# A change to a kernel

A Trainium2 kernel in Tile. Each change is traced through the code before it is run; then its result is given, and at the end why.

## The inputs

From the reference program:

~~~python
D_MODEL = 1024
BATCH = 1
SEQ = 512
DEPTH = 1
GRID_W = 64
CTX_LEN = 256
N_MIX_GROUPS = 4
D_GROUP = D_MODEL // N_MIX_GROUPS
D_MIX = N_MIX_GROUPS * D_GROUP
A_HEADS = 4
A_QK = 32
A_V = D_GROUP // A_HEADS
Q_BLOCK = 128
ROPE_BASE = 10000.0
B_HEADS = 4
B_DIM = D_GROUP // B_HEADS
WIN_R = 8
WIN_C = 16
POOL_SIZES = (2, 4, 8, 16)
POOL_CH = D_GROUP // len(POOL_SIZES)
HY_CH = D_GROUP
HY_ORDER = 2
HY_SHORT = 3
HY_BANDS = 16
HY_EMB = 1 + 2 * HY_BANDS
HY_HIDDEN = 64
HY_SIN_FREQ = 1.0
HY_MIN_DECAY = math.log(1e-2) / 1.5
HY_MAX_DECAY = math.log(1e-2) / 0.3
D_IN = 2 * A_HEADS * 2 * A_QK + A_HEADS * A_V + 3 * B_HEADS * B_DIM + D_GROUP + (HY_ORDER + 1) * HY_CH
N_EXPERTS = 16
N_EXPERT_GROUPS = 4
TOPK_GROUPS = 1
TOP_K = 2
D_EXPERT = 512
EPS = 1e-6
kernel_name = 'hybrid_diffusion_parallel_heads_moe'
F32 = jnp.float32
_drawn_inputs = setup_inputs
def setup_inputs(seed: int = 0) -> dict:
    key = jax.random.key(seed)
    ks = iter(jax.random.split(key, 40))
    def nrm(shape, s):
        return s * jax.random.normal(next(ks), shape, F32)
    return {
        'x': nrm((BATCH, SEQ, D_MODEL), 1.0),
        'c': nrm((BATCH, D_MODEL), 1.0),
        'ctx': nrm((BATCH, CTX_LEN, D_MODEL), 1.0),
        'c_ctx': nrm((D_MODEL,), 1.0),
        'norm1_g': 1.0 + nrm((DEPTH, D_MODEL), 0.1),
        'norm2_g': 1.0 + nrm((DEPTH, D_MODEL), 0.1),
        'ada_w': nrm((DEPTH, D_MODEL, 6 * D_MODEL), 0.5 * D_MODEL ** -0.5),
        'ada_b': nrm((DEPTH, 6 * D_MODEL), 0.02),
        'w_in': nrm((DEPTH, D_MODEL, D_IN), D_MODEL ** -0.5),
        'w_out': nrm((DEPTH, D_MIX, D_MODEL), D_MIX ** -0.5),
        'a_lambda': nrm((DEPTH, 4, A_QK), 0.1),
        'a_subln_g': 1.0 + nrm((DEPTH, A_V), 0.1),
        'b_rpb': nrm((DEPTH, B_HEADS, 2 * WIN_R - 1, 2 * WIN_C - 1), 0.1),
        'pool_w': nrm((DEPTH, len(POOL_SIZES), POOL_CH, POOL_CH), POOL_CH ** -0.5),
        'pool_scale': 1.0 + nrm((DEPTH, D_GROUP), 0.1),
        'hy_short_w': nrm((DEPTH, HY_SHORT, (HY_ORDER + 1) * HY_CH), 0.5),
        'hy_short_b': nrm((DEPTH, (HY_ORDER + 1) * HY_CH), 0.02),
        'hy_f_w1': nrm((DEPTH, HY_EMB, HY_HIDDEN), HY_EMB ** -0.5),
        'hy_f_b1': nrm((DEPTH, HY_HIDDEN), 0.1),
        'hy_f_w2': nrm((DEPTH, HY_HIDDEN, HY_HIDDEN), HY_HIDDEN ** -0.5),
        'hy_f_b2': nrm((DEPTH, HY_HIDDEN), 0.1),
        'hy_f_w3': nrm((DEPTH, HY_HIDDEN, HY_ORDER * 2 * HY_CH), HY_HIDDEN ** -0.5),
        'hy_f_b3': nrm((DEPTH, HY_ORDER * 2 * HY_CH), 0.1),
        'hy_skip': nrm((DEPTH, HY_ORDER, HY_CH), 0.5),
        'router_w': nrm((D_MODEL, N_EXPERTS), D_MODEL ** -0.5),
        'router_b': nrm((N_EXPERTS,), 0.01),
        'moe_w1': nrm((DEPTH, N_EXPERTS, D_MODEL, D_EXPERT), D_MODEL ** -0.5),
        'moe_w3': nrm((DEPTH, N_EXPERTS, D_MODEL, D_EXPERT), D_MODEL ** -0.5),
        'moe_w2': nrm((DEPTH, N_EXPERTS, D_EXPERT, D_MODEL), D_EXPERT ** -0.5),
        'final_g': 1.0 + nrm((D_MODEL,), 0.1),
    }
def setup_inputs(seed=0):
    import zlib
    import numpy as np
    out = dict(_drawn_inputs(seed))
    spreads = {}
    factors = {'a_lambda': 8.0, 'b_rpb': 32.416, 'a_subln_g': 3.203, 'pool_scale': 3.227}
    for name, (base, spread) in spreads.items():
        noise = np.random.default_rng([zlib.crc32(name.encode()), seed]).standard_normal(out[name].shape)
        drawn = base * np.exp(spread * noise) if base else spread * noise
        out[name] = jnp.asarray(drawn.astype(out[name].dtype))
    for name, factor in factors.items():
        out[name] = (out[name] * factor).astype(out[name].dtype)
    return out
~~~

## The kernel

This version passes the check below. Parts that the changes do not touch are left out, as marked.

~~~python
import math
from contextlib import ExitStack
import concourse.bass as bass
import concourse.tile as tile
from concourse import mybir
from concourse._compat import with_exitstack
F32 = mybir.dt.float32
F32R = mybir.dt.float32r
I32 = mybir.dt.int32
AF = mybir.ActivationFunctionType
ALU = mybir.AluOpType
AX = mybir.AxisListType
PSUM = bass.MemoryType.PSUM
# ... lines 14 to 41 left out
def tile_hybrid_block(ctx, tc, ins, out):
    nc = tc.nc
    V, A, G, T, SY = nc.vector, nc.scalar, nc.gpsimd, nc.tensor, nc.sync
    def open_pool(name, side=None, space=None):
        st = ExitStack()
        kw = {"space": space} if space is not None else {"reuse_waits": "tile"}
        if side is not None:
            kw["side"] = side
        return st.enter_context(tc.tile_pool(name=name, bufs=1, **kw)), st
    def classes(pool, *sizes):
        def get(shape, dt, name, bufs=None):
            n = 4 * math.prod(shape[1:])
            for size, cnt in sizes:
                if n <= size:
                    return pool.tile(shape, dt, tag=f"c{size}", name=name, bufs=cnt)
            raise ValueError(name)
        return get
    def f(ap):
        return ap.bitcast(F32)
    def split(hi, lo, src, eng=None):
        A.copy(hi, src)
        (eng or V).tensor_sub(lo, src, f(hi))
    def mm3(ps, a, b, start, stop):
        T.matmul(ps, a[0], b[0], start=start, stop=False)
        T.matmul(ps, a[0], b[1], start=False, stop=False)
        T.matmul(ps, a[1], b[0], start=False, stop=stop)
# ... lines 68 to 71 left out
    wsp, _s = open_pool("wsp", "left")
    ctx.enter_context(_s)
    dr = ctx.enter_context(tc.tile_pool(name="dr", bufs=1, space=DRAM))
    NRAW, NWH = 2, 2
    class Weights:
# ... lines 77 to 86 left out
        def split(self, upto):
            for i in range(len(self.hi), min(upto, len(self.srcs))):
                self.load(i + 1)
                if not self.srcs[i][1]:
                    self.hi[i] = None
                    continue
                hi = wsp.tile([128, 2048], F32R, tag="wh", name="wh", bufs=NWH)
                lo = wsp.tile([128, 2048], F32R, tag="wl", name="wl", bufs=NWH)
                if len(self.srcs[i]) > 2:
                    self.srcs[i][2](self.raw[i])
                split(hi, lo, self.raw[i], self.srcs[i][1])
                self.hi[i] = [hi, lo]
# ... lines 99 to 101 left out
        def get(self, i):
            self.load(i + 1 + self.ahead)
            self.split(i + 1)
            if self.hi[i] is None:
                return self.raw[i]
            return self.hi[i]
    def behind(ins, first, sync=True):
        kind = mybir.DependencyClass.Sync if sync else mybir.DependencyClass.NoSync
        tc.add_manual_dep(ins.ins, first.ins.name, mybir.DependencyInfo(kind, mybir.DependencyReason.DATA),
                          reason="load order")
# ... lines 112 to 180 left out
        A.activation(dst, ssq, AF.Sqrt, scale=1.0 / n, bias=epsb)
        V.reciprocal(dst, dst)
    def load_x(src, nt, first=None):
        xs = []
        for j in range(nt):
# ... lines 186 to 189 left out
            xs.append(t)
        return xs
    def norm_x(xs):
        nt = len(xs)
        rs = t1.tile([128, nt], F32, name=f"rs{nt}")
        for j in range(nt):
            s1 = t1.tile([128, 1024], F32, tag="xsq", name="xsq", bufs=1)
# ... lines 197 to 216 left out
    def sine(dst, p, bias):
        u = fw([64, 512], F32, "su")
        k = fw([64, 512], F32, "sk")
        V.tensor_scalar(u, p, bias, None, op0=ALU.add)
        V.tensor_scalar(k, u, TWO_PI_INV, MAGIC, op0=ALU.mult, op1=ALU.add)
        V.tensor_scalar(k, k, MAGIC, None, op0=ALU.subtract)
# ... lines 223 to 226 left out
        A.activation(dst, u, AF.Sin)
    def filters():
        p = xbank("f1", (64, 512))
        T.matmul(p, w1s, zt, start=True, stop=True)
# ... lines 231 to 235 left out
        T.matmul(p, w2s[:, 0:64], h1, start=True, stop=True)
# ... lines 237 to 240 left out
        for n in range(2):
            hh = fw([128, 4, 2, 256], F32, "hh")
            sqs = fw([128, 2, 256], F32, "sqs")
            for j in range(4):
                p = xbank("f3")
                T.matmul(p, h2[:, j * 128:(j + 1) * 128], w3s[:, n * 512:(n + 1) * 512], start=True, stop=True)
# ... lines 247 to 252 left out
                if n == 0 and j in (1, 2):
                    for q in range(2):
                        behind(G.dma_start(dftf[j - 1][q], ins["dftf"][:, j - 1, q]), W1.ld[LD_D])
# ... lines 256 to 258 left out
            for nm, op in (("s", ALU.add), ("d", ALU.subtract)):
                t = fw([128, 4, 256], F32, "hsd")
                (G if nm == "s" else V).tensor_tensor(t, hh[:, :, 0, :], hh[:, :, 1, :], op=op)
                split(hsp[nm][0], hsp[nm][1], t)
            yield 1
            ss = xbank("ss", (128, 256))
            for dd in range(2):
                T.matmul(ss, ones, sqs[:, dd, :], start=(dd == 0), stop=(dd == 1))
# ... lines 267 to 270 left out
            for ft in range(2):
                fwd = dftf[ft]
                pk = []
                for m in range(4):
                    p = xbank("fk", (128, 256))
# ... lines 276 to 279 left out
                    if m % 2 == 0:
                        t2 = fw([128, 2, 256], F32, "fk")
                        pk.append(t2)
# ... lines 283 to 295 left out
    split(s4[:, :, 0:2], s4[:, :, 2:4], sl)
    pm = pst.tile([128, 16, 4], F32, tag="t", name="pm", bufs=4)
# ... lines 298 to 300 left out
    def ada1():
        for c in range(8):
            t = W1.next()
            w = [hslot(c % 3 * 2 + q, [128, 2048], f"ad{q}") for q in range(2)]
            A.copy(w[0], t)
            for eng, cs_ in ((V, slice(0, ADC[c])), (G, slice(ADC[c], 2048))):
                if cs_.start < cs_.stop:
                    eng.tensor_sub(w[1][:, cs_], t[:, cs_], f(w[0][:, cs_]))
            wv = [t_.rearrange("p (k n) -> p k n", k=8) for t_ in w]
            p = jbank("ad", (4, 256))
            for k in range(8):
                for q in range(2):
                    T.matmul(p, s4[:, k, :], wv[q][:, k, :], start=(k == 0 and q == 0), stop=(k == 7 and q == 1))
            r = t1.tile([4, 256], F32, tag="adr", name="adr", bufs=1)
            A.copy(r, p)
            for m in range(2):
                T.transpose(pm[:, c * 2 + m, :], r[:, m * 128:(m + 1) * 128], ident[0:4, 0:4])
# ... lines 318 to 322 left out
    def modulate(xs, vi):
        nt = len(xs)
        n = nt * 128
        for k in range(8):
            p = tbank("xt")
            for j in range(nt):
                T.transpose(p[:, j * 128:(j + 1) * 128], xs[j][:, k * 128:(k + 1) * 128], ident)
            hf = t1.tile([128, 512], F32, tag="hf", name="hf", bufs=2)
            if vi == 0:
                hi, lo = hT[0][k // 4][:, k % 4, :], hT[1][k // 4][:, k % 4, :]
            else:
                hi, lo = hC[0][:, k, :], hC[1][:, k, :]
            A.activation(hi, p[:, :n], AF.Identity, scale=m1[:, k, vi:vi + 1], bias=md[:, k, vi:vi + 1])
            V.tensor_scalar(hf[:, :n], p[:, :n], m1[:, k, vi:vi + 1], md[:, k, vi:vi + 1], op0=ALU.mult, op1=ALU.add)
            (G if k % 2 else V).tensor_sub(lo, hf[:, :n], f(hi))
# ... lines 338 to 346 left out
    W1.split(9)
# ... lines 348 to 351 left out
    def ada_acc(get, i):
        acc = get([128, 1024], F32, "acc") if get else htp.tile([128, 1024], F32, tag="acc", name="acc", bufs=1)
# ... lines 354 to 361 left out
    def ada_fin(i, acc):
        for q in range(2):
            p = jbank("mr", (1, 512))
            T.matmul(p, ones[:, 0:1], acc[:, q * 512:(q + 1) * 512], start=True, stop=True)
            V.tensor_copy(acc[0:1, q * 512:(q + 1) * 512], p)
        A.dma_start(rowd[i:i + 1, :], acc[0:1, :])
        if i in (1, 2):
            p = jbank("rcol", (128, 8))
            for k in range(8):
                T.transpose(p[:, k:k + 1], acc[0:1, k * 128:(k + 1) * 128], ident[0:1, 0:1])
# ... lines 372 to 376 left out
    srcs, at = [(ins["w_in"][GS[0]], G)], {GS[0]: 0}
    for g, nx in zip(GS, GS[1:] + (None,)):
        if nx is not None:
            at[nx] = len(srcs)
            srcs.append((ins["w_in"][nx], G))
        ada_at[g] = [ada_seq.pop(0) for _ in range(ADA_N.get(g, 0))]
        for i, c in ada_at[g]:
            at[i, c] = len(srcs)
            srcs.append((ins["ada2"][i, c], None))
    rest = [(i, c) for i, c in ada_seq]
    for i, c in rest:
        at[i, c] = len(srcs)
        srcs.append((ins["ada2"][i, c], None))
# ... lines 390 to 404 left out
    def mid(g, get):
        k = GS.index(g) + 1
        flush()
        if k < len(GS):
            W2.split(at[GS[k]] + 1)
        for i, c in ada_at[g]:
# ... lines 411 to 414 left out
            if c == 3:
                fins.append((i, acc_of[i]))
# ... lines 417 to 419 left out
    def proj_T(g, with_ctx, use, get=None):
        w = proj_w(g)
        for m in range(2):
            pl = jbank("pl")
            for k in range(8):
                mm3(pl, [t[:, k, m * 128:(m + 1) * 128] for t in w], [hT[q][k // 4][:, k % 4, :] for q in range(2)],
# ... lines 426 to 436 left out
            if m == 0:
                if g == 9:
                    W2.split(1)
                else:
                    mid(g, get)
            use(m, pl, pc)
# ... lines 443 to 456 left out
    def put_mix(get, kt_, src):
        if kt_ // 2 in mixt:
            m = mixt[kt_ // 2]
            split(m[:, 0, kt_ % 2], m[:, 1, kt_ % 2], src)
            return
        put.append(kt_)
        t = get([128, 2, 512], F32R, "mx")
        split(t[:, 0], t[:, 1], src)
# ... lines 465 to 473 left out
    def short_conv(u, g, m, pl):
        hb = pw([128, 512], F32, "hb")
        A.copy(hb.rearrange("p (r c) -> p c r", r=8), pl.rearrange("p (c r) -> p c r", r=8))
        ct = g * 2 + m
        A.activation(u, hb, AF.Identity, scale=shw[:, 6 + ct:7 + ct], bias=shb[:, ct:ct + 1])
# ... lines 479 to 481 left out
    def tr_time(u):
        p = sbank("ut")
        uu = u.rearrange("p (s q) -> p s q", q=2)
        for j in range(4):
            T.transpose(p[:, j * 128:(j + 1) * 128], uu[:, (j % 2) * 128:(j % 2) * 128 + 128, j // 2], ident)
        return p.rearrange("p (j c) -> p j c", j=4)
    def use_v(m, pl, pc):
        u = pw([128, 512], F32, "hu")
        short_conv(u, 2, m, pl)
        p = tr_time(u)
        split(vt[:, 0, :, m * 128:(m + 1) * 128], vt[:, 1, :, m * 128:(m + 1) * 128], p)
    def use_x1(m, pl, pc):
        u = pw([128, 512], F32, "hu")
        short_conv(u, 0, m, pl)
        p = tr_time(u)
        A.copy(x1T[:, :, m * 128:(m + 1) * 128], p)
    def use_x2(m, pl, pc):
        short_conv(x2c[:, m, :], 1, m, pl)
# ... lines 500 to 504 left out
    def spectra(n, src, ys, n0, n1):
        for ft in range(2):
# ... lines 507 to 511 left out
            for par, pp in ((0, pe), (1, po)):
                for cs in range(2):
                    for st in range(2):
                        mm3(pp[:, cs * 256:(cs + 1) * 256],
                            [w[:, st, cs * 2 + par, :] for w in fwd],
                            [src[:, q, par * 2 + st, :] for q in range(2)], st == 0, st == 1)
            es = hw([128, 512], F32, "es")
            A.copy(es, pe)
# ... lines 520 to 543 left out
            split(y[:, 0], y[:, 1], t)
            ys.append(y)
            if ft == 1:
                yield n1 - n1 // 2
    def hyconv():
        ys = []
        yield from spectra(0, vt, ys, 4, 8)
        zt2 = hw([128, 2, 4, 256], F32R, "zt2")
        for par in range(2):
            p = xbank("pz")
            gi = dfti[par]
            for st in range(2):
                for ft in range(2):
                    for cs in range(2):
                        mm3(p[:, st * 256:(st + 1) * 256],
                            [gi[q][:, ft, cs, st * 128:(st + 1) * 128] for q in range(2)],
                            [ys[ft][:, q, par * 2 + cs, :] for q in range(2)],
                            ft == 0 and cs == 0, ft == 1 and cs == 1)
            z = hw([128, 2, 256], F32, "zz")
            V.tensor_mul(z, p.rearrange("p (s c) -> p s c", s=2), x1T[:, par * 2:par * 2 + 2, :])
            split(zt2[:, 0, par * 2:par * 2 + 2, :], zt2[:, 1, par * 2:par * 2 + 2, :], z)
            yield 1 if par == 0 else 4
        ys = []
        yield from spectra(1, zt2, ys, 4, 8)
        for m in range(2):
            p = xbank("py")
            for par in range(2):
                for ft in range(2):
                    for cs in range(2):
                        mm3(p[:, par * 256:(par + 1) * 256],
                            [ys[ft][:, q, par * 2 + cs, m * 128:(m + 1) * 128] for q in range(2)],
                            [dfti[par][q][:, ft, cs, :] for q in range(2)],
                            ft == 0 and cs == 0, ft == 1 and cs == 1)
# ... lines 577 to 592 left out
    def use_aqk(dst, rope, scale=1.0):
        def use(m, pl, pc):
            q = pw([128, 512], F32, "aq")
            A.activation(q, pl, AF.Copy, scale=scale)
            p = sbank("rp")
            T.matmul(p, rotp, q, start=True, stop=True)
# ... lines 599 to 603 left out
            split(qs[:, 0, :512], qs[:, 1, :512], q)
            n = 512
            if pc is not None:
                split(qs[:, 0, 512:], qs[:, 1, 512:], pc)
                n = 768
            for i in range(2):
                SY.dma_start(dst[i, m * 128:(m + 1) * 128, :], f(qs[:, i, :n]))
        return use
    def put_v(dst, get):
        def use(j, p):
            t = get([128, 256], F32, "bvs")
            (A.copy if j % 2 else V.tensor_copy)(t, p)
            SY.dma_start(dst[j * 128:(j + 1) * 128, :], t)
# ... lines 617 to 633 left out
    gb["g1"] = rb_.tile([128, 1024], F32, tag="gb", name="g1b", bufs=1)
# ... lines 635 to 640 left out
    def attnA():
        avs = aw([128, 6, 256], F32, "av")
        SY.dma_start(avs, avd.rearrange("(j p) c -> p j c", p=128))
        tiles = [(h, qt) for h in range(4) for qt in range(4)]
        qk, ss, st = {}, {}, {}
        def load(h):
            qs = aw([96, 2, 512], F32R, "qst")
            ks = aw([96, 2, 768], F32R, "kst")
            for cmp in range(2):
                r0 = h * 64 + cmp * 32
                for i, (qi, ki) in enumerate(((0, 0), (1, 0), (0, 1))):
# ... lines 652 to 654 left out
        def scores(h, qt, cmp):
            qs, ks = qk[h]
            s = pss.tile([128, 1024], F32, tag="s", name="s", bufs=2)
            q = qs[:, cmp, qt * 128:(qt + 1) * 128]
            T.matmul(s[:, 0:512], q, ks[:, cmp, 0:512], start=True, stop=True)
            T.matmul(s[:, 512:768], q, ks[:, cmp, 512:768], start=True, stop=True)
            ss[h, qt, cmp] = s
        def av(h, qp, aT):
            po = xbank("poA", (128, 256))
            for c in range(6):
                T.matmul(po, avs[:, c, (h // 2) * 128:(h // 2 + 1) * 128], aT[:, c, :], start=(c == 0), stop=(c == 5))
            rr = slice((h % 2) * 64, (h % 2) * 64 + 64)
            A.copy(st["os"][rr, qp * 256:(qp + 1) * 256], po[rr, :])
        def soft(ti, h, qt):
            if qt == 0 and h + 1 < 4:
                load(h + 1)
            ml = cst.tile([128, 4], F32, tag="ml", name="ml", bufs=6)
# ... lines 672 to 688 left out
        def outp(h, qt):
# ... lines 690 to 696 left out
            for g in range(2):
                n = 4 if g == 0 else 2
                p = xbank("tA", (128, n * 128))
                for i in range(n):
                    c = g * 4 + i
                    T.transpose(p[:, i * 128:(i + 1) * 128], a[:, c * 128:(c + 1) * 128], ident)
                (A.copy if g == 0 else V.tensor_copy)(aT[:, g * 4:g * 4 + n, qq * 128:qq * 128 + 128],
# ... lines 704 to 709 left out
            if qt == 3 and h % 2 == 1:
# ... lines 711 to 715 left out
                T.matmul(p, bone, o2, start=True, stop=True)
# ... lines 717 to 726 left out
        for ti, (h, qt) in enumerate(tiles):
# ... lines 728 to 733 left out
    def spill_b(m, shape, name, dst):
        if m == 0:
            near[name] = rb_.tile(shape, F32R, tag="rb", name=name + "0", bufs=NRB)
            return near[name], lambda: None
        t = pw(shape, F32R, name)
        return t, lambda: A.dma_start(dst, f(t[:]))
    def use_bk(m, pl, pc):
        t, put = spill_b(m, [128, 2, 768], "bk", bkd)
        split(t[:, 0, :512], t[:, 1, :512], pl)
        split(t[:, 0, 512:], t[:, 1, 512:], pc)
        put()
    def use_bq(m, pl, pc):
        q = pw([128, 512], F32, "bq")
        A.activation(q, pl, AF.Copy, scale=-0.125)
        t, put = spill_b(m, [128, 2, 512], "bq", bqd)
        split(t[:, 0], t[:, 1], q)
# ... lines 750 to 755 left out
    def use_pool(m, pl, pc):
# ... lines 757 to 760 left out
        A.copy(ub[:, PAD:PAD + 512].rearrange("p (r c) -> p c r", r=8), pl.rearrange("p (c r) -> p c r", r=8))
# ... lines 762 to 776 left out
        def fin():
            p = jbank("pp")
            T.matmul(p, pwt[:, m, :], sm, start=True, stop=True)
# ... lines 780 to 783 left out
        late.append(fin)
# ... lines 785 to 788 left out
    def projB():
        yield from proj_T(4, True, use_bk, pw)
        yield from proj_T(6, False, use_pool, pw)
        for i, _ in enumerate(proj_N(5, put_v(bvd, pw), pw)):
# ... lines 793 to 801 left out
    def attnB():
# ... lines 803 to 807 left out
        for g in range(2):
            mixt[g] = rel["r2"].tile([128, 2, 2, 512], F32R, tag="r2", name=f"mix{g}", bufs=NR2)
# ... lines 810 to 813 left out
        def bw(shape, dt, name, n):
            return bp_.tile(shape, dt, tag=name, name=name, bufs=n)
# ... lines 816 to 820 left out
        tiles = [(h, qt) for h in range(4) for qt in range(4)]
        ld, sB, st = {}, {}, {}
        def load(hp):
# ... lines 824 to 830 left out
            cs_ = slice(hp * 128, hp * 128 + 128)
            SY.dma_start(bv, bvd[:, cs_].rearrange("(j p) c -> p j c", p=128))
            SY.dma_start(bvx, bvd[64:448, cs_].rearrange("(j p) c -> p j c", p=128))
# ... lines 834 to 838 left out
        def scores(h, qt):
            bq, bk, _, _ = ld[h // 2]
            rr = slice((h % 2) * 64, (h % 2) * 64 + 64)
# ... lines 842 to 851 left out
        for ti, (h, qt) in enumerate(tiles):
# ... lines 853 to 862 left out
            ml = cst.tile([128, 4], F32, tag="ml", name="ml", bufs=6)
            V.tensor_sub(e[:, :256], p[:, :256], bias[:, qt, :])
            A.copy(e[:, 256:], p[:, 256:])
# ... lines 866 to 873 left out
            if rest and ti >= R0 and ti % RK == 0:
# ... lines 875 to 878 left out
                if not rest:
                    fins.append((i, acc_of[i]))
# ... lines 881 to 885 left out
            for i in range(4):
                T.transpose(p[:, i * 128:(i + 1) * 128], e[:, i * 128:(i + 1) * 128], ident)
            (A.copy if ti % 2 else V.tensor_copy)(eT[:, :, qq * 128:qq * 128 + 128],
                                                  p.rearrange("p (c q) -> p c q", q=128))
            if qq == 1:
# ... lines 891 to 893 left out
                for i in range(2):
                    T.matmul(po, bv[:, 4 + i, :], eT[:, 2 + i, :], start=(i == 0), stop=False)
                for q2 in range(2):
                    qt_ = qp * 2 + q2
                    for i in range(2):
                        vv_ = bv[:, (0 if qt_ == 0 else 2) + i, :] if qt_ in (0, 3) else bvx[:, qt_ - 1 + i, :]
                        T.matmul(po[:, q2 * 128:(q2 + 1) * 128], vv_, eT[:, i, q2 * 128:(q2 + 1) * 128], start=False,
                                 stop=(q2 == 1 and i == 1))
                rr = slice((h % 2) * 64, (h % 2) * 64 + 64)
                A.copy(st["os"][rr, qp * 256:(qp + 1) * 256], po[rr, :])
# ... lines 904 to 928 left out
    def wo_unit(w, half, j, kh, ks):
        p = psb.tile([128, 512], F32, tag="w", name="pw", bufs=4)
# ... lines 931 to 937 left out
    def wout1():
# ... lines 939 to 952 left out
        for half in range(2):
            w2.append(W2.next())
# ... lines 955 to 960 left out
    for i, _ in enumerate(fillB):
# ... lines 962 to 983 left out
    T.matmul(p, ones, rsum, start=True, stop=True)
    A.copy(b16, p)
# ... lines 986 to 988 left out
    V.scalar_tensor_tensor(sc2b, sc2b, 1.0, n2b, op0=ALU.add, op1=ALU.mult)
    plT = {}
    def rlogit(j, half):
        p = psb.tile([128, 512], F32, tag="w", name="tH", bufs=4)
        for i in range(4):
            k = half * 4 + i
            T.transpose(p[:, i * 128:(i + 1) * 128], xl[j][:, k * 128:(k + 1) * 128], ident)
        ht = we([128, 4, 128], F32, "htr")
        A.copy(ht, p.rearrange("p (c q) -> p c q", q=128))
        if half == 0:
            plT[j] = jbank("plT", (16, 128))
        for i in range(4):
            k = half * 4 + i
            T.matmul(plT[j], rw2[:, k, :], ht[:, i, :], start=(k == 0), stop=(k == 7))
    put_h = {}
    def rnorm(j):
# ... lines 1005 to 1007 left out
        A.activation(s1, xv, AF.Square, accum_out=r)
        rstd_of(r, r, 1024.0)
        lt = we([16, 128], F32, "lt")
        A.copy(lt, plT[j])
        p = xbank("pl2", (128, 16))
        T.transpose(p, lt, ident[0:16, 0:16])
# ... lines 1014 to 1016 left out
        for n in range(2):
            cs_ = slice(n * 512, n * 512 + 512)
            V.scalar_tensor_tensor(hl[:, cs_], xv[:, cs_], r, sc2b[:, cs_], op0=ALU.mult, op1=ALU.mult)
            G.tensor_add(hl[:, cs_], hl[:, cs_], sh2b[:, cs_])
# ... lines 1021 to 1024 left out
    for n, (j, half) in enumerate(units):
# ... lines 1026 to 1038 left out
    MB = {"ohp": ("x", 4), "xTs": ("x", 4), "xT0": ("x", 4), "xT1": ("x", 4), "ysb": ("y", 2), "yhi": ("x", 4), "ylo": ("x", 4), "hsum": ("hsum", 1),
          "hs": ("hs", 2), "hxs": ("hx", 2), "hx0": ("hx", 2), "hx1": ("hx", 2)}
    def mp(shape, dt, name):
        tag, n = MB[name]
        return mo_.tile(shape, dt, tag=tag, name=name, bufs=n)
    def small(shape, name, dt=F32):
# ... lines 1045 to 1049 left out
    V.tensor_reduce(mx, lg, axis=AX.X, op=ALU.max)
    sco = small([128, 4, 16], "r_sc")
    V.tensor_tensor(sco, lg, mx.to_broadcast([128, 4, 16]), op=ALU.subtract)
    last_act = A.activation(sco, sco, AF.Exp)
    behind(put_h[3](), last_act, False)
    wp_s.close()
    V.tensor_reduce(mx, sco, axis=AX.X, op=ALU.add)
    V.reciprocal(mx, mx)
    V.tensor_tensor(sco, sco, mx.to_broadcast([128, 4, 16]), op=ALU.mult)
    sel = small([128, 4, 16], "r_sel")
    V.tensor_tensor(sel, sco, b4(rbias), op=ALU.add)
# ... lines 1061 to 1066 left out
    V.tensor_reduce(fl(gs), pr, axis=AX.X, op=ALU.max)
    def ranks(dst, src, n, nm):
# ... lines 1069 to 1074 left out
        V.tensor_reduce(dst, t.rearrange("p n m a b -> p (n m) (a b)"), axis=AX.X, op=ALU.add)
# ... lines 1076 to 1088 left out
    T.matmul(pc_, ones, fl(M), start=True, stop=True)
    pp_ = xbank("ppos", (128, 64))
    T.matmul(pp_, ltri, fl(M), start=True, stop=True)
# ... lines 1092 to 1095 left out
    V.scalar_tensor_tensor(key, cnt, 16.0, ekey, op0=ALU.mult, op1=ALU.add)
# ... lines 1097 to 1100 left out
    V.tensor_reduce(rk, cmp_, axis=AX.X, op=ALU.add)
# ... lines 1102 to 1129 left out
        V.tensor_scalar(q_, sk, MAGIC, None, op0=ALU.add)
        V.tensor_scalar(q_, q_, MAGIC, None, op0=ALU.subtract)
# ... lines 1132 to 1141 left out
    def lookup(p, ohp, oht, msk, val, k4, after=None, vafter=None):
# ... lines 1143 to 1145 left out
        if vafter is not None:
            behind(o, vafter, False)
        for i in range(k4.start, k4.stop):
            m = T.matmul(fl(p), ohp[:, i, :], oht[:, i].rearrange("p a b -> p (a b)"), start=(i == 0), stop=(i == 7))
            if after is not None:
                behind(m, after, False)
# ... lines 1152 to 1155 left out
    ohp = mp([128, 8, 128], F32R, "ohp")
# ... lines 1157 to 1159 left out
    halves = (slice(0, 4), slice(4, 8))
# ... lines 1161 to 1164 left out
    V.tensor_scalar(ids, pid, OOB, None, op0=ALU.add)
    NXG = 2
    order = [0, 1, 8, 9, 2, 10, 3, 11, 4, 12, 5, 13, 6, 7, 14, 15]
    tiles = []
    for s in order:
        for q in range(2 if ND_LO <= s < ND_LO + ND else 1):
            col = s + q + (s > ND_LO) + (s > ND_LO + 1)
            tiles.append((s, q, s >= NE - NSM or (s == ND_LO + 1 and q == 1), col))
# ... lines 1173 to 1178 left out
        return G.indirect_dma_start(out=xg[0:rows], out_offset=None, in_=hld[:, :],
                                    in_offset=bass.IndirectOffsetOnAxis(ap=tab["ids"][0:rows, 0, tix:tix + 1], axis=0),
                                    bounds_check=511, oob_is_err=False)
    for i in range(NXG):
        gin = gather(xgs[i], tiles[i][3], rows_of(i))
    gate = small([128, 2, 4], "r_gate")
    tt = small([128, 2, 4, 16], "r_tt")
    behind(V.tensor_tensor(tt, oh, sco[:, None].to_broadcast([128, 2, 4, 16]), op=ALU.mult), crit, False)
    V.tensor_reduce(gate, tt, axis=AX.X, op=ALU.add)
# ... lines 1188 to 1201 left out
    A.copy(gsl, pgt[:, 0, :])
    gsl_op = V.tensor_add(gsl, gsl, pgt[:, 1, :])
    tab["gsl"] = gsl
    behind(V.tensor_tensor(cmp_, rk[:, None, :].to_broadcast([128, 16, 16]),
# ... lines 1206 to 1208 left out
    V.tensor_reduce(eos, cmp_, axis=AX.X, op=ALU.add)
    eosi = small([128, 16], "r_eosi", I32)
    behind(G.tensor_copy(eosi, eos), gin, False)
    cap = small([128, 16], "r_cap")
    behind(V.tensor_scalar(cap, un, -64.0, None, op0=ALU.mult), crit, False)
# ... lines 1214 to 1216 left out
    V.tensor_scalar(nx, cd, 0.5, None, op0=ALU.is_gt)
    for th in (128.5, 256.5):
        V.scalar_tensor_tensor(nx, cd, th, nx, op0=ALU.is_gt, op1=ALU.add)
# ... lines 1220 to 1222 left out
    V.tensor_tensor_scan(xi, nx, zz, 0.0, op0=ALU.add, op1=ALU.add)
# ... lines 1224 to 1226 left out
    psm, psm_s = open_pool("psm", None, PSUM)
# ... lines 1228 to 1231 left out
    def ring_tile(name):
        pool, tag, n = ring[rot[0] % len(ring)]
        rot[0] += 1
        return pool.tile([128, 2048], F32, tag=tag, name=name, bufs=n)
    mw = ins["moe_w"]
    mwr = mw.rearrange("e c p n -> (e c p) n")
    g2b = rb_.tile([128, 1024], F32, tag="gb", name="g2b", bufs=1)
    SY.dma_start(g2b, rowd[3].partition_broadcast(128))
    def x_prep(xg, get, small=False):
# ... lines 1241 to 1244 left out
        r = 64 if small else 128
        for g in range(2):
            p = psm.tile([128, 4, r], F32, tag="tp", name="tpx", bufs=2)
            for i in range(4):
                k = g * 4 + i
                T.transpose(p[:, i, :], xg[0:r, k * 128:(k + 1) * 128], ident[0:r, 0:r])
            k4 = slice(g * 4, g * 4 + 4)
            if small:
                split(xT[:, k4, 0, :], xT[:, k4, 1, :], p)
            else:
                split(xT[0][:, k4, :], xT[1][:, k4, :], p)
# ... lines 1256 to 1261 stand in the diff
            return T.matmul(ps, x[:, k, :], w[1], start=False, stop=stop)
        else:
            mm3(ps, [t[:, k, :] for t in x], w, start, stop)
    def up(st, c, w):
        if c == 0:
            tag, n = st.get("pt", ("h", 2))
            st["ph"] = psm.tile([128, 2, 512], F32, tag=tag, name="h", bufs=n)
        wv = [t_.rearrange("p (k n) -> p k n", k=4) for t_ in w]
        for i in range(4):
            k = (c // 2) * 4 + i
            mm(st, st["ph"][:, c % 2, :], st["xT"], k, [v[:, i, :] for v in wv], k == 0, k == 7)
    def act(st, tix, get):
        ph = st["ph"]
        r = 128
        if st["small"]:
            r = 64
            sb = get([64, 2, 512], F32, "hsum")
            A.copy(sb, ph[64:128])
# ... lines 1280 to 1282 left out
        A.activation(hs, ph[:, 0], AF.Silu)
        V.scalar_tensor_tensor(hs, hs, tab["gsl"][0:r, tix:tix + 1], ph[:, 1], op0=ALU.mult, op1=ALU.mult)
        st["hs"] = hs
    def act_t(st, get):
        r = 64 if st["small"] else 128
        p = psm.tile([128, 4, r], F32, tag="tp", name="tph", bufs=2)
        for i in range(4):
            T.transpose(p[:, i, :], st["hs"][:, i * 128:(i + 1) * 128], ident[0:r, 0:r])
        if st["small"]:
            hx = get([128, 4, 2, 64], F32R, "hxs")
            split(hx[:, :, 0, :], hx[:, :, 1, :], p)
            st["hx"] = hx.rearrange("p k a b -> p k (a b)")
# ... lines 1295 to 1320 stand in the diff
            if st["small"]:
                A.copy(ysb[:, cs_], pf[64:128, cs_])
                V.tensor_add(ysb[:, cs_], pf[0:64, cs_], ysb[:, cs_])
                V.tensor_mul(ysb[:, cs_], ysb[:, cs_], g2b[0:64, cs_])
            else:
                V.tensor_mul(ysb[:, cs_], pf[:, cs_], g2b[:, cs_])
        G.indirect_dma_start(out=xld[:, :],
                             out_offset=bass.IndirectOffsetOnAxis(ap=tab["ids"][0:r, 0, tix:tix + 1], axis=0),
                             in_=ysb, in_offset=None, bounds_check=511, oob_is_err=False, compute_op=ALU.add)
    NW = 4
    AHEAD = 3
    LAST, WL = 2, 10
    NPO = 1
    WC = 1280
    def w_moe(i):
        i %= NW
        pool, x, n = (wsp, "", NWH) if i < NWH else (rc_, "2", NW - NWH)
        return [pool.tile([128, 2048], F32R, tag=q + x, name=q, bufs=n) for q in ("wh", "wl")]
    of = lambda s: [t for t, x in enumerate(tiles) if x[0] == s]
# ... lines 1340 to 1342 left out
    for n, s in enumerate(order):
# ... lines 1344 to 1347 left out
    chunks = []
    last_use = {}
    for i, (t, c) in enumerate(steps):
        k = (tiles[t][0], c)
        if k not in chunks:
            chunks.append(k)
        last_use[k] = i
    eids = {}
    wq = {}
    flight = []
    def paced(ins):
        if len(flight) >= 3:
            tc.add_manual_dep(ins.ins, flight[-3].ins.name,
# ... lines 1361 to 1367 stand in the diff
        return [slice(i * 512 // n, (i + 1) * 512 // n) for i in range(n)]
    k4v = lambda t: t.rearrange("p (k n) -> p k n", k=4)
    def load_w(t, s, c):
        if s < 2:
            src = mw[s, c]
        else:
            if s not in eids:
                eids[s] = SY.value_load(eosi[0:1, s:s + 1], min_val=0, max_val=NE - 1)
            src = mw[bass.ds(eids[s], 1), c].rearrange("e p n -> p (e n)")
        if (s, c) not in byc:
            paced(SY.dma_start(t, src))
            return
        src = mw[bass.ds(eids[s], 1), 4:6].rearrange("e c p (k n) -> p (e c) k n", k=2)
        for cs_ in cuts((s, c)):
            o = (c - 4) * 512
            for i in range(2):
                ld = SY.dma_start(k4v(t)[:, 2 * i:2 * i + 2, cs_], src[:, i, :, o + cs_.start:o + cs_.stop])
            flight.append(ld)
    loads = [k for k in chunks if k[0] < 2] + [k for k in chunks if k[0] > 1]
    raws = {}
    last_sub = []
    def load_next():
        kl = loads[len(raws)]
        raws[kl] = ring_tile("mw")
        load_w(raws[kl], *kl)
    def ensure(m):
        n = len(wq)
        while n <= m:
            k = chunks[n]
            while k not in raws:
                load_next()
# ... lines 1399 to 1425 stand in the diff
    prepped = [0]
    def prep_next():
        k = prepped[0]
        if k < len(tiles):
            sts[k]["xT"] = x_prep(xgs[k % NXG], mp, tiles[k][2])
            if k + NXG < len(tiles):
                gather(xgs[k % NXG], tiles[k + NXG][3], rows_of(k + NXG))
            prepped[0] += 1
    NDN = 2
    dup = mo_.tile([128, 2, 64], F32, name="dup")
    V.tensor_copy(dup, ident[:, None, 0:64].to_broadcast([128, 2, 64]))
    idf = small([128, NDN], "d_id")
    dense, ohd = [], []
    def dense_ids():
        for i in range(NDN):
            st, tix = sts[len(tiles) - NDN + i], tiles[len(tiles) - NDN + i][3]
            if st["small"]:
                t_ = small([128, 1], "d_t")
                V.tensor_copy(t_, ids[:, 0, tix:tix + 1])
                p = psm.tile([128, 1], F32, tag="tp", name="dup", bufs=2)
                T.matmul(p, fl2(dup), t_, start=True, stop=True)
                V.tensor_copy(idf[:, i:i + 1], p)
            else:
                V.tensor_copy(idf[:, i:i + 1], ids[:, 0, tix:tix + 1])
            ohd.append(mo_.tile([128, 512], F32R, name=f"ohd{i}"))
# ... lines 1451 to 1465 stand in the diff
    for i, (t, c) in enumerate(steps):
        k = (tiles[t][0], c)
        m = cidx[k]
        ensure(m)
        for d in range(1, 2):
            if m + d < len(chunks) and (m + d < NW or last_use[chunks[m + d - NW]] < i):
                ensure(m + d)
        st = sts[t]
        while prepped[0] < len(tiles) and first[prepped[0]] <= i + AHEAD:
            prep_next()
        if c < 4:
            up(st, c, wq[k])
        else:
            if c == 4:
                act_t(st, mp)
            down(st, c, wq[k], k)
        if c == 3:
            act(st, tiles[t][3], mp)
        if k in byc:
            dense_y(st, mp, c - 4, cuts(k))
        elif c == 5:
            if t < len(tiles) - NDN:
                finish(st, tiles[t][3], mp)
            else:
# ... lines 1490 to 1496 stand in the diff
    fg = half(big[4], 0)
    r0 = [cst.tile([128, 2], F32, name=f"xr{j}") for j in range(4)]
    dst = sts[len(tiles) - NDN:]
# ... lines 1500 to 1518 stand in the diff
            if j == 0:
                behind(o, flight[-1], False)
        for n in range(2):
            for i in range(NDN):
                for j in range(4):
                    delta(j, i, n)
            if n == 1:
                A.activation(exw, f(dst[-1]["yd"][1][:, 1023:1024]), AF.Sqrt, scale=0.0, bias=epsb)
            for j in range(4):
                xv, o, r = xvs[j], os_[j], r0[j][:, 0:1]
                V.tensor_add(xv[:, H[n]], pds[j, n], xv[:, H[n]])
                A.activation(o[:, H[1]], xv[:, H[n]], AF.Square, accum_out=r0[j][:, n:n + 1])
                if n == 0:
                    G.tensor_mul(o[:, H[0]], xv[:, H[0]], fg[:, H[0]])
# ... lines 1533 to 1535 left out
                A.activation(o[:, H[0]], o[:, H[0]], AF.Copy, scale=r)
                V.scalar_tensor_tensor(o[:, H[1]], xv[:, H[1]], r, fg[:, H[1]], op0=ALU.mult, op1=ALU.mult)
                for h in H:
# ... lines 1539 to 1541 left out
    with tc.If(nxv > 0):
        ov_, ov_s = open_pool("over", "left")
        owp = {"owh": (wsp, "wh", NWH), "owl": (wsp, "wl", NWH)}
        def ow(shape, dt, name):
            pool, tag, n = owp.get(name, (ov_, name, 1))
            return pool.tile(shape, dt, tag=tag, name=name, bufs=n)
# ... lines 1548 to 1567 left out
        for nm, val in (("i", vid), ("g", vg)):
            o_ = ow([128, 8, val.shape[2], NX], F32R, "ox" + nm)
            p = psm.tile([128, val.shape[2], NX], F32, tag="tp", name="px" + nm, bufs=2)
# ... lines 1571 to 1574 left out
            px.append(p)
# ... lines 1576 to 1578 left out
        A.copy(tab["gsl"], px[1][:, 0, :])
# ... lines 1580 to 1582 left out
        for i in range(NX):
            st = {"small": False, "pt": ("y", 1)}
            gather(xo, i)
            st["xT"] = x_prep(xo, ow)
            for c in range(6):
                t = big[2]
                G.indirect_dma_start(out=t, out_offset=None, in_=mwr,
                                     in_offset=bass.IndirectOffsetOnAxis(ap=wix[:, i, c:c + 1], axis=0))
                w = [ow([128, 2048], F32R, q) for q in ("owh", "owl")]
                split(w[0], w[1], t)
                if c == 4:
                    act(st, i, ow)
                    act_t(st, ow)
# ... lines 1596 to 1601 stand in the diff
    rb_s.close()
    rx_s.close()
    r2_s.close()
    psm_s.close()
def _consts():
    import numpy as np
    f32 = np.float32
    c = {}
    pos = np.arange(S)
    t_of = (pos % 8) * 64 + pos // 8
    ca = np.zeros((128, NC_A), f32)
# ... lines 1613 to 1636 left out
    cs = np.stack([np.cos(ang), np.sin(ang)], 0).astype(f32)
    c["rope"] = np.ascontiguousarray(cs[:, :, i % 16].transpose(2, 0, 1))
# ... lines 1639 to 1644 left out
    c["zt"] = np.ascontiguousarray(z[par].T)
    lo, hi = math.log(1e-2) / 1.5, math.log(1e-2) / 0.3
    deltas = np.abs(np.linspace(lo, hi, 256, dtype=f32))
# ... lines 1648 to 1653 left out
    mats = [np.cos(we), np.cos(wo), np.sin(we), np.sin(wo), np.cos(we).T, np.sin(we).T]
# ... lines 1655 to 1664 left out
    for w in (2, 4, 8, 16):
        cnt.append(np.clip(ti + w // 2, 0, S) - np.clip(ti - w // 2, 0, S))
# ... lines 1667 to 1669 left out
def _layout(inp):
# ... lines 1671 to 1679 left out
    colf = lambda a: a.reshape(-1, 128).T
# ... lines 1681 to 1748 left out
~~~

## The check

Each version is built for the chip and then run in the instruction-level simulator with its race detector on. The run must end, and the outputs must be finite and agree with the reference within bounds. A version can fail by a data race, a semaphore race, a deadlock, NaN or inf, wrong values, a read of memory that it has not written, or a refusal by the build. The simulator fills memory that was never written with NaN and refuses most reads of bytes that still belong to an earlier tile. Tile gives a tile its slot at its first write; tiles of one tag take their slots in the order in which the code first writes them, while other ready work may be reordered; a deadlock over slots is found when the kernel is built.

## Change 1, to the kernel above

~~~diff
--- before.py
+++ after.py
@@ -1256,6 +1256,7 @@
         if small:
             return xT.rearrange("p k a b -> p k (a b)")
         return xT
+    fl2 = lambda t: t.rearrange("p a b -> p (a b)")
     def mm(st, ps, x, k, w, start, stop):
         if st["small"]:
             T.matmul(ps, x[:, k, :], w[0], start=start, stop=False)
@@ -1295,26 +1296,34 @@
         else:
             st["hx"] = [get([128, 4, 128], F32R, f"hx{q}") for q in range(2)]
             split(st["hx"][0], st["hx"][1], p)
+    def py_halves():
+        pds["a"] = psm.tile([128, 2, 512], F32, tag="y", name="y", bufs=1)
+        pds["b"] = psm.tile([128, 2, 512], F32, tag="h", name="y", bufs=2)
     def down(st, c, w, k_=None):
-        if c == 4:
-            st["py"] = psm.tile([128, 2, 512], F32, tag="y", name="y", bufs=1)
+        if k_ in byc:
+            if c == 4:
+                py_halves()
+                st["py"] = [pds["a"][:, 0], pds["b"][:, 0]]
+        elif c == 4:
+            p = psm.tile([128, 2, 512], F32, tag="y", name="y", bufs=1)
+            st["py"] = [p[:, 0], p[:, 1]]
+            st["pf"] = fl2(p)
         if k_ in byc:
             wv = [k4v(t_) for t_ in w]
             for cs_ in cuts(k_):
                 for i in range(4):
-                    o = mm(st, st["py"][:, c - 4, cs_], st["hx"], i, [v[:, i, cs_] for v in wv], i == 0, i == 3)
+                    o = mm(st, st["py"][c - 4][:, cs_], st["hx"], i, [v[:, i, cs_] for v in wv], i == 0, i == 3)
             pe_last[:] = [o]
             return
         wv = [t_.rearrange("p (k n) -> p k n", k=2) for t_ in w]
         for i in range(2):
             fk = (c - 4) * 2 + i
             for n in range(2):
-                mm(st, st["py"][:, n, :], st["hx"], fk, [v[:, i, n * 512:(n + 1) * 512] for v in wv], fk == 0, fk == 3)
+                mm(st, st["py"][n], st["hx"], fk, [v[:, i, n * 512:(n + 1) * 512] for v in wv], fk == 0, fk == 3)
     def finish(st, tix, get, parts=1):
         r = 64 if st["small"] else 128
         ysb = get([r, 1024], F32, "ysb")
-        py = st["py"]
-        pf = py.rearrange("p a b -> p (a b)")
+        pf = st["pf"]
         w = 1024 // parts
         for n in range(parts):
             cs_ = slice(n * w, n * w + w)
@@ -1361,7 +1370,10 @@
                               mybir.DependencyInfo(mybir.DependencyClass.Sync, mybir.DependencyReason.DATA),
                               reason="loads in flight")
         flight.append(ins)
+    NFINE = 4
+    H = [slice(0, 512), slice(512, 1024)]
     byc = chunks[-2:]
+    pds = {}
     pe_last = []
     def cuts(k):
         n = LAST if k == chunks[-1] else 1
@@ -1399,27 +1411,28 @@
             t, w = raws[k], w_moe(n)
             cs = cuts(k)
             for ps in cs:
-                if len(cs) == 1:
-                    v = [t] + w
-                    wc = (0, 0, 2048, 0)[n] if n < NW else WC
-                    end = 2048
+                pl = []
+                if len(cs) > 1:
+                    e = ps.stop - ps.start
+                    pl.append(([k4v(x)[:, :, ps] for x in [t] + w], e, WL * e // 16))
+                elif k in chunks[len(chunks) - NFINE:]:
+                    pl += [([x[:, h] for x in [t] + w], 1024, WC // 2) for h in (slice(0, 1024), slice(1024, 2048))]
                 else:
-                    v = [k4v(x)[:, :, ps] for x in [t] + w]
-                    end = ps.stop - ps.start
-                    wc = WL * end // 16
-                ci = A.copy(v[1], v[0])
-                if n < 4:
-                    behind(ci, last_act, False)
-                for eng, e in ((V, slice(0, wc)), (G, slice(wc, end))):
-                    if e.start < e.stop:
-                        q = [x[..., e] for x in v]
-                        o = eng.tensor_sub(q[2], q[0], f(q[1]))
-                        if n == 3:
-                            behind(o, gin, False)
-                        if eng is V:
-                            last_sub[:] = [o]
-                        if n < NW and eng is V:
-                            behind(o, gsl_op, False)
+                    pl.append(([t] + w, 2048, (0, 0, 2048, 0)[n] if n < NW else WC))
+                for v, end, wc in pl:
+                    ci = A.copy(v[1], v[0])
+                    if n < 4:
+                        behind(ci, last_act, False)
+                    for eng, e in ((V, slice(0, wc)), (G, slice(wc, end))):
+                        if e.start < e.stop:
+                            q = [x[..., e] for x in v]
+                            o = eng.tensor_sub(q[2], q[0], f(q[1]))
+                            if n == 3:
+                                behind(o, gin, False)
+                            if eng is V:
+                                last_sub[:] = [o]
+                            if n < NW and eng is V:
+                                behind(o, gsl_op, False)
             wq[k] = w
             n += 1
     sts = [{"small": t[2]} for t in tiles]
@@ -1451,15 +1464,23 @@
             for j in range(4):
                 V.tensor_scalar(ohd[i][:, j * 128:(j + 1) * 128], iota, float(128 * j), idf[:, i:i + 1], op0=ALU.add,
                                 op1=ALU.is_equal)
-    fl2 = lambda t: t.rearrange("p a b -> p (a b)")
     def dense_y(st, get, n, cs):
         if n == 0:
-            st["yd"] = [get([128, 1024], *x) for x in ((F32, "ysb"), (F32R, "yhi"), (F32R, "ylo"))]
+            st["yd"] = [get([128, 1024], *x) for x in ((F32, "ysb"), (F32R, "yhi"), (F32R, "ylo"))[:3 - (ONE and st["small"])]]
         for c in cs:
             cs_ = slice(n * 512 + c.start, n * 512 + c.stop)
-            y, hi, lo = [t[:, cs_] for t in st["yd"]]
-            V.tensor_mul(y, st["py"][:, n, c], g2b[:, cs_])
-            split(hi, lo, y)
+            y, hi = [t[:, cs_] for t in st["yd"][:2]]
+            V.tensor_mul(y, st["py"][n][:, c], g2b[:, cs_])
+            if len(st["yd"]) == 3:
+                split(hi, st["yd"][2][:, cs_], y)
+            else:
+                A.copy(hi[0:64], y[0:64])
+                if n == 0 and c.start == 0:
+                    st["yl"] = get([128, 1024], F32, "ylo")
+                ylo = st["yl"]
+                V.tensor_sub(ylo[64:128, cs_], y[0:64], f(hi[0:64]))
+                V.tensor_add(hi[64:128], ylo[64:128, cs_], y[64:128])
+    ONE = True
     dense_ids()
     nxv = nc.values_load(nxi[0:1, 0:1], min_val=0, max_val=NX)
     cidx = {k: i for i, k in enumerate(chunks)}
@@ -1490,7 +1511,6 @@
                 for n in range(2):
                     dense_y(st, mp, n, cuts(k))
     half = lambda t, i: t[:, (i % 2) * 1024:(i % 2) * 1024 + 1024]
-    H = [slice(0, 512), slice(512, 1024)]
     big = [ring_tile("fin") for _ in range(5)]
     xvs = [half(big[j // 2], j) for j in range(4)]
     os_ = [half(big[2 + j // 2], j) for j in range(4)]
@@ -1500,19 +1520,21 @@
     SY.dma_start(fg, ins["fg"].partition_broadcast(128))
     def delta(j, i, n):
         if i == 0:
-            if n == 1 and j < 2:
+            if (j, n) in ((3, 0), (0, 1)):
                 pds[j, n] = psm.tile([128, 512], F32, tag="tp", name="pd", bufs=2)
+            elif (j, n) in ((2, 0), (1, 1)):
+                pds[j, n] = pds["ab"[n]][:, 1]
             else:
                 if j % 2 == 0:
-                    pds["p"] = psm.tile([128, 2, 512], F32, tag="h", name="pd", bufs=2)
+                    pds["p"] = psm.tile([128, 2, 512], F32, tag="yh"[1 - n], name="pd", bufs=2 - n)
                 pds[j, n] = pds["p"][:, j % 2]
-        for q in range(2):
-            o = T.matmul(pds[j, n], ohd[i][:, j * 128:(j + 1) * 128], dst[i]["yd"][1 + q][:, H[n]],
-                     start=(i == 0 and q == 0), stop=(i == NDN - 1 and q == 1))
+        ys = dst[i]["yd"][1:]
+        for q, y in enumerate(ys):
+            o = T.matmul(pds[j, n], ohd[i][:, j * 128:(j + 1) * 128], y[:, H[n]],
+                         start=(i == 0 and q == 0), stop=(i == NDN - 1 and q == len(ys) - 1))
             if q == 0 and (i, n) in HOLD:
                 behind(o, pe_last[0], False)
     HOLD = ((0, 1),)
-    pds = {}
     def last():
         for j in range(4):
             o = SY.dma_start(xvs[j], xld[j * 128:(j + 1) * 128, :])
@@ -1596,6 +1618,7 @@
                 (up if c < 4 else down)(st, c, w)
             finish(st, i, ow)
         ov_s.close()
+        py_halves()
         last()
     mo_s.close()
     rs_s.close()
~~~

### Trace

1. The diff, hunk by hunk.
 - `fl2` moves above `mm`.
 - `py_halves` makes two two-bank PSUM tiles: `pds["a"]` (tag "y", bufs 1) and `pds["b"]` (tag "h", bufs 2). `down` makes `st["py"]` a list of bank views and adds `st["pf"]`; `finish` reads `st["pf"]`.
 - `NFINE`, `H` and `pds` are defined near `byc`.
 - `ensure` builds a list `pl` of pieces, and the last four chunks are split in two halves.
 - `dense_y` gets a path for small tiles, with one F32R operand instead of two.
 - `delta` places its accumulators anew over tags "tp", "h", "y" and the second banks of `a` and `b`.
 - `py_halves()` is added before `last()` inside `tc.If`.

2. Names. `down` uses `byc` and `k4v`, and `py_halves` uses `pds`; all are bound before the first `down` call in the steps loop. `ONE = True` precedes the first `dense_y`. `fl2(dup)` in `dense_ids` finds the moved lambda. `H` has no second definition between the old and new place in the printed lines. Every name resolves.

3. PSUM total. "tp" is `[128, 4, 128]` F32, one bank, times 2. "h" is two banks times 2, and "y" is two banks once. That is 2 + 4 + 2 = 8 banks, as before. `pds["b"]` has "h"'s own shape and the new "y" tile has `a`'s shape, so no tag grows.

4. `down` for an ordinary tile, c = 4: `p` takes tag "y" and `st["py"]` is `[p[:, 0], p[:, 1]]`, each `[128, 512]`. `mm(st, st["py"][n], ...)` writes the same banks with the same start flags. Inside `tc.If`, `k_` is None, `None in byc` is false, and `st["pf"]` is set at c = 4 before `finish` reads it. For tile 14, which goes to `dense_y`, `st["py"][n]` is bank n. Nothing moves here.

5. `down` for the last tile. At c = 4, `cuts` gives one slice 0:512, with matmuls into `a[:, 0]`. At c = 5, slices 0:256 and 256:512 go into `b[:, 0]`. Does the second slice's `start=True` damage the first? It clears the bits of the bank, not the data, and the first slice's group is already closed at i == 3. The Trainium skill's PSUM page says exactly that for a `first_mm`. The first slice survives.

6. Slots of "h". Late order of first writes: ph14, ph15, `b`, then `pds["p"]` of n = 0. `b` takes the slot of ph14, read out by `act` of that tile. `pds["p"]` takes the slot of ph15, read out by `act` at c = 3 of the last tile. Can a hoisted delta take a slot ahead of `b`? First writes of one tag keep code order, so it queues behind `b`'s first matmul at c = 5. That matmul needs only ph14's release and its weights, neither of which depends on a delta. There is no cycle.

7. `delta`, n = 0. j = 0 and 1: `p[:, 0]`, `p[:, 1]` on tag `"yh"[1]` = "h", bufs 2. j = 2: `pds["a"][:, 1]`. j = 3: a "tp" tile. n = 1: j = 0 is "tp", j = 1 is `pds["b"][:, 1]`, j = 2 and 3 are a new tile on `"yh"[0]` = "y", bufs 1. Within one n each j has its own bank, so interleaving i = 0 over four j's opens one group per bank, and no `start` clears another's bits.

8. Does the new "y" tile at n = 1 overwrite `a` too soon? `a[:, 0]` is read by `dense_y` and `a[:, 1]` by `V.tensor_add(xv[:, H[n]], pds[j, n], ...)` at n = 0. Both are traced before the n = 1 deltas, so the release precedes the new first write. The add waits only on n = 0 matmuls, which precede in code. No wait points backward.

9. Could a delta write `a[:, 1]` while VectorE reads `a[:, 0]`? Those are different banks of one tile, and the PSUM page of the Trainium skill puts the collision at bank × quadrant. `b[:, 1]` against `b[:, 0]` is the same case.

10. Start and stop flags. For a full tile `ys` has two entries: start at q = 0, i = 0. For a small one `len(ys)` is 1, and at i = 1 `q == len(ys) - 1` gives stop at q = 0. If both are small, start is at i = 0 and stop at i = 1. `HOLD` takes (0, 1) with q == 0, and `pe_last` was set at c = 5; its last assignment comes from the small branch of `mm`, which returns the matmul.

11. `dense_y` for a small tile. `3 - (True and True)` is 2, so `yd` is `[ysb, yhi]`. `V.tensor_mul` fills y on all 128 rows. Then `hi[0:64]` is the rounded y. `ylo[64:128]` = y[0:64] − hi[0:64] is F32, and `hi[64:128]` = that residue + y[64:128]. Every byte of `hi` that the delta reads is written: rows 0:64 by ScalarE, rows 64:128 by VectorE, over both n and all slices.

12. Is the sum right? `dup` gives row m the id of row m mod 64, so `ohd` sends r and r + 64 to one token. The matmul sums hi + (y_top − hi) + y_bottom, the wanted value. Only the small second half is rounded a second time; y_bottom is the product of the low part of hx, so its rounding is of second order. Values hold.

13. Legality of that path. `V.tensor_sub(ylo[64:128], y[0:64], f(hi[0:64]))` has both SBUF inputs at quadrant 0 and the output at quadrant 2. The hang the VectorE page warns of needs inputs in different quadrants. `V.tensor_add` has all three at 64. The output start differing from the input start is a shift by whole quadrants, and no rule in the Trainium skill forbids it; the page's model has inputs and output with separate start quadrants. `hi` is F32R from both writers, as `lo` in `split` already is from VectorE.

14. Is `st["yl"]` defined? It is made when n == 0 and `c.start == 0`. For the last tile at c = 4 the only slice starts at 0; for tile 14 the loop over n starts at 0. At n = 1 the same tile is used, rows 64:128 only, each column written immediately before it is read. On tag "x" (4 slots), yhi and ylo of two tiles used to stay until the end; now a small tile's ylo is freed after its last add. The pressure falls.

15. `ensure`. A normal chunk gives one piece `([t] + w, 2048, ...)` with the old `wc` formula. A fine chunk gives halves 0:1024 and 1024:2048, VectorE 0:640 and GpSimd 640:1024 within each, with full coverage. For the cut chunk, e = 256, `wc` = 160, view `k4v(x)[:, :, ps]`. The inner loop reuses the name `e`, but the number was already stored in the tuple and is recomputed per `ps`. `last_act`, `gin`, `gsl_op` and `last_sub` are attached as before.

16. The `tc.If` body. Tile use there puts "y" under ph and py; `py_halves()` then makes fresh `a` and `b`, so no stale view is written. First writes: `p` on "h" at n = 0, `b` on "h" at n = 1 j = 1, two slots for two tiles. `a` is first written at n = 0 j = 2, then the "y" tile at n = 1. Banks `a[:, 0]` and `b[:, 0]` stay unwritten there and are not read. Lines 1539 to 1541, which would show the call of `last()` outside the If, are left out.

17. Weighing. No fault was followed to an end. The riskiest new access is the delta into `pds["a"][:, 1]` with tag "y" reused at n = 1; it is closed by `V.tensor_add(xv[:, H[n]], pds[j, n], xv[:, H[n]])` at n = 0, traced before the n = 1 deltas. Second comes the partition-shifting `V.tensor_sub`. The forecast is that the version passes, with a remaining doubt about slot order among hoisted deltas.

Verdict before the run: it passes the check (chance of passing: 82 in 100).

### Result

The version passed the check.

## Why change 1 passed

A near version deadlocked:

~~~text
DeadlockException: Deadlock detected!
Tile pd_8137 (needed by I-8138, InstMatmult from kernel.py::1529) is waiting for a slot of tag 'h' of pool 'psm' (bufs=2); all of that tag's slots are held by pd_8112, y_6679.
Tile h_6917 (needed by I-6918, InstMatmult from kernel.py::65) is waiting for a slot of tag 'y' of pool 'psm' (bufs=1); all of that tag's slots are held by y_6678.
Tile owh_6952 (needed by I-6954, InstTensorCopy from kernel.py::62) is waiting for a slot of tag 'wh' of pool 'wsp' (bufs=2); all of that tag's slots are held by owh_6913, owh_6933.
If the tiles on a line above must be live at the same time, raise bufs= for their tag or give some of them another tag.
[cut]
~~~

From that version to this one:

~~~diff
--- before.py
+++ after.py
@@ -1297,9 +1297,11 @@
             st["hx"] = [get([128, 4, 128], F32R, f"hx{q}") for q in range(2)]
             split(st["hx"][0], st["hx"][1], p)
+    def py_halves():
+        pds["a"] = psm.tile([128, 2, 512], F32, tag="y", name="y", bufs=1)
+        pds["b"] = psm.tile([128, 2, 512], F32, tag="h", name="y", bufs=2)
     def down(st, c, w, k_=None):
         if k_ in byc:
             if c == 4:
-                pds["a"] = psm.tile([128, 2, 512], F32, tag="y", name="y", bufs=1)
-                pds["b"] = psm.tile([128, 2, 512], F32, tag="h", name="y", bufs=2)
+                py_halves()
                 st["py"] = [pds["a"][:, 0], pds["b"][:, 0]]
         elif c == 4:
@@ -1474,8 +1476,10 @@
             else:
                 A.copy(hi[0:64], y[0:64])
+                if n == 0 and c.start == 0:
+                    st["yl"] = get([128, 1024], F32, "ylo")
+                ylo = st["yl"]
                 V.tensor_sub(ylo[64:128, cs_], y[0:64], f(hi[0:64]))
                 V.tensor_add(hi[64:128], ylo[64:128, cs_], y[64:128])
     ONE = True
-    ylo = mp([128, 1024], F32, "ysb")
     dense_ids()
     nxv = nc.values_load(nxi[0:1, 0:1], min_val=0, max_val=NX)
@@ -1523,5 +1527,5 @@
             else:
                 if j % 2 == 0:
-                    pds["p"] = psm.tile([128, 2, 512], F32, tag="h", name="pd", bufs=2)
+                    pds["p"] = psm.tile([128, 2, 512], F32, tag="yh"[1 - n], name="pd", bufs=2 - n)
                 pds[j, n] = pds["p"][:, j % 2]
         ys = dst[i]["yd"][1:]
@@ -1615,4 +1619,5 @@
             finish(st, i, ow)
         ov_s.close()
+        py_halves()
         last()
     mo_s.close()
~~~

The fragile place is the PSUM ring around `tc.If`. `down` uses `pds["a"]` on tag "y" (bufs=1) and `pds["b"]` on "h", and `last()` reuses their second banks in `delta`. Inside the If, `st = {"small": False, "pt": ("y", 1)}` puts the overflow tile's `h` on that same "y" slot.

The near version called `last()` there without fresh halves. The slot of `y_6678` could not be released before `last()` used it, while `h_6917`, earlier in the body, needed it: "all of that tag's slots are held by y_6678". `last()` uses it inside the body too, so the outer `a` stays live across the body and the wait closes on itself. `owh_6952` is likely backed up behind the stalled matmuls. `pd_8137` likely waits on `pd_8112`, whose reader needs `xv` loaded after the overflow tile's scatter.

The added `py_halves()` before `last()` rebinds both names, so the `last()` in the body no longer touches the old tiles and they need not live through it. Tag `"yh"[1 - n]` moves the n = 1 pair to "y", leaving "h" with the n = 0 pair and `b`. Whether either edit alone suffices was not run. The deciding rule, that a slot is freed only after the last access to its tile, fits the message and is consistent with the slot rule in the check. The near version's `ylo` is not in the printed message.

On a chip. No chip run of this version is shown, and a pass in the simulator leaves that open.

The trace in hindsight. The forecast was right. Steps 6 to 8 and 16 decided it: the first-write order on "h" and "y", and the fresh halves in the If. Three statements are too strong, though none changes the forecast. Step 8 says that the add at n = 0 "waits only on n = 0 matmuls", but it also reads `xv`, which `last()` loads from `xld`; inside the If that load follows the overflow tile's scatter, which is likely what held `pd_8112` in the near version. Step 6 says that the first matmul into `b` needs only ph14's release and its weights, but it also reads `st["hx"]`. Step 1 says that the last four chunks are split in two halves, but `chunks[-1]` takes the `len(cs) > 1` branch and keeps its column cuts, as step 15 has it. Step 16 credited `py_halves()` only with avoiding a stale view. It did not say that without it the outer `a` stays live across the body and starves the overflow `h` on tag "y" with bufs=1, so the real risk was half closed, and step 17 ranked the n = 1 reuse first instead. Step 16 also noted that the `last()` call outside the If lies in left-out lines. The pass settles, for the builder and simulator, the doubts about slot order and about the partition-shifting `V.tensor_sub`.

To carry over. When a PSUM tile made before a `tc.If` is reused by a function called at the end of that body, check whether the body first needs another tile of the same tag, since the late use keeps the slot held through it.
